# A change to a kernel

A Trainium2 kernel in raw Bass. Each change is traced through the code before it is run; then its result is given, and at the end why.

## The inputs

From the reference program:

~~~python
D_MODEL = 1024
BATCH = 1
SEQ = 1024
DEPTH = 1
CHUNK = 64
N_MIXERS = 2
D_FF = 2816
N_Q_HEADS = 16
N_KV_HEADS = 4
HEAD_DIM = 64
GQA_GROUP = N_Q_HEADS // N_KV_HEADS
Q_DIM = N_Q_HEADS * HEAD_DIM
KV_DIM = N_KV_HEADS * HEAD_DIM
QKV_DIM = Q_DIM + 2 * KV_DIM
WINDOW = 128
WINDOW_CHUNKS = WINDOW // CHUNK
N_PREV_CHUNKS = WINDOW_CHUNKS - 1
KEY_SPAN = WINDOW_CHUNKS * CHUNK
EXPAND = 2
D_INNER = EXPAND * D_MODEL
SSM_HEAD_DIM = 64
SSM_HEADS = D_INNER // SSM_HEAD_DIM
SSM_GROUPS = 8
HEADS_PER_GROUP = SSM_HEADS // SSM_GROUPS
D_STATE = 128
CONV_WIDTH = 4
CONV_DIM = D_INNER + 2 * SSM_GROUPS * D_STATE
IN_PROJ_DIM = D_INNER + CONV_DIM + SSM_HEADS
DT_MIN = 0.001
DT_MAX = 0.1
NORM_EPS = 1e-6
kernel_name = "hybrid_swa_sink_mamba2_macaron"
_drawn_inputs = setup_inputs
def setup_inputs(seed: int = 0) -> dict:
    key = jax.random.key(seed)
    ks = iter(jax.random.split(key, 40))
    n_attn = (DEPTH + N_MIXERS - 1) // N_MIXERS
    n_ssm = (DEPTH + N_MIXERS - 2) // N_MIXERS
    f32 = jnp.float32
    def nrm(shape, fan_in):
        return jax.random.normal(next(ks), shape, f32) * fan_in ** -0.5
    def gain(shape):
        return 1.0 + 0.02 * jax.random.normal(next(ks), shape, f32)
    def small(shape, s=0.01):
        return s * jax.random.normal(next(ks), shape, f32)
    x = jax.random.normal(next(ks), (BATCH, SEQ, D_MODEL), f32)
    u = jax.random.uniform(next(ks), (n_ssm, SSM_HEADS), f32)
    dt0 = jnp.exp(u * (math.log(DT_MAX) - math.log(DT_MIN)) + math.log(DT_MIN))
    dt_bias = dt0 + jnp.log(-jnp.expm1(-dt0))
    a_log = jnp.log(jax.random.uniform(next(ks), (n_ssm, SSM_HEADS), f32, 1.0, 16.0))
    return {
        "x": x,
        "ffn1_norm": gain((DEPTH, D_MODEL)),
        "ffn1_w_gate": nrm((DEPTH, D_MODEL, D_FF), D_MODEL),
        "ffn1_w_up": nrm((DEPTH, D_MODEL, D_FF), D_MODEL),
        "ffn1_w_down": nrm((DEPTH, D_FF, D_MODEL), D_FF),
        "mix_norm": gain((DEPTH, D_MODEL)),
        "ffn2_norm": gain((DEPTH, D_MODEL)),
        "ffn2_w_gate": nrm((DEPTH, D_MODEL, D_FF), D_MODEL),
        "ffn2_w_up": nrm((DEPTH, D_MODEL, D_FF), D_MODEL),
        "ffn2_w_down": nrm((DEPTH, D_FF, D_MODEL), D_FF),
        "attn_w_qkv": nrm((n_attn, D_MODEL, QKV_DIM), D_MODEL),
        "attn_b_qkv": small((n_attn, QKV_DIM)),
        "attn_sinks": small((n_attn, N_Q_HEADS), 0.5),
        "attn_w_o": nrm((n_attn, Q_DIM, D_MODEL), Q_DIM),
        "attn_b_o": small((n_attn, D_MODEL)),
        "ssm_w_in": nrm((n_ssm, D_MODEL, IN_PROJ_DIM), D_MODEL),
        "ssm_conv_w": nrm((n_ssm, CONV_WIDTH, CONV_DIM), CONV_WIDTH),
        "ssm_conv_b": small((n_ssm, CONV_DIM)),
        "ssm_dt_bias": dt_bias,
        "ssm_a_log": a_log,
        "ssm_d": gain((n_ssm, SSM_HEADS)),
        "ssm_norm": gain((n_ssm, D_INNER)),
        "ssm_w_out": nrm((n_ssm, D_INNER, D_MODEL), D_INNER),
        "final_norm": gain((D_MODEL,)),
    }
def setup_inputs(seed=0):
    import zlib
    import numpy as np
    out = dict(_drawn_inputs(seed))
    spreads = {}
    factors = {'ffn1_norm': 6.908,
     'mix_norm': 8.0,
     'ffn2_norm': 21.663,
     'attn_b_qkv': 5.3,
     'attn_sinks': 8.0,
     'attn_b_o': 46.32,
     'final_norm': 8.441}
    for name, (base, spread) in spreads.items():
        noise = np.random.default_rng([zlib.crc32(name.encode()), seed]).standard_normal(out[name].shape)
        drawn = base * np.exp(spread * noise) if base else spread * noise
        out[name] = __import__('jax').numpy.asarray(drawn.astype(out[name].dtype))
    for name, factor in factors.items():
        out[name] = (out[name] * factor).astype(out[name].dtype)
    return out
~~~

## The kernel

This version passes the check below. Parts that the changes do not touch are left out, as marked.

~~~python
from contextlib import ExitStack
import concourse.bass as bass
from concourse import mybir
P = 128
T, D, F = 1024, 1024, 2816
TT, KD = T // P, D // P
HALF = 512
GROUP = 2 * P
GROUPS = F // GROUP
HEADS, KV_HEADS, DH, CHUNK = 16, 4, 64, 64
KV_DIM = KV_HEADS * DH
EPS = 1e-6
RING = 4
TURN_LAG = 3
F32, F32R = mybir.dt.float32, mybir.dt.float32r
ALU, ACT, AX = mybir.AluOpType, mybir.ActivationFunctionType, mybir.AxisListType
DOWN_UNITS = 2 * TT
QKV_UNITS = 4 + 10
O_UNITS = 32
R_FFN1 = 0
R_QKV = R_FFN1 + GROUPS * DOWN_UNITS
R_O = R_QKV + 2 * QKV_UNITS
R_FFN2 = R_O + 2 * O_UNITS
S_FFN1 = 0
S_QKV = S_FFN1 + 6 * GROUPS
S_O = S_QKV + 24
S_FFN2 = S_O + 16
U_FFN1, U_FFN2 = 0, 4 * GROUPS
N_FFN1, N_MIX, N_FFN2, N_FINAL = 0, TT, 2 * TT, 3 * TT
QKV_TILES = [("v", 0, 0), ("v", 1, 0)] + [t for i in range(2)
                                          for t in [("k", i, 0)] + [("q", i, e) for e in range(4)]]
QKV_SLOT = [1, 3, 5]
Q_SLOT = {(0, 0): 4, (0, 1): 0, (1, 0): 2, (1, 1): 4}
SPLIT_AHEAD = [[16], [17], [18], [19, 20], [21], [22], [23], []]
def o_slots(group):
    if group % 2 == 0:
        return 1, 3
    return (0, 5) if group < 4 else (4, 5)
def turn_bank(m):
    return 4 + 2 * (m % 2) if m < N_FFN1 + TT else 2
def qkv_done(n):
    half, j = divmod(n, 12)
    return R_QKV + half * QKV_UNITS + (4 if j < 2 else 4 + j - 1)
def trunk(nc, x, ffn1_norm, ffn1_w_gate, ffn1_w_up, ffn1_w_down, mix_norm, ffn2_norm,
# ... lines 45 to 53 left out
    def sb(name, region, shape, dt=F32, skip=0):
        return nc.alloc_sbuf_tensor_at(name, shape, dt, offset=place[region] + skip)
    x_res = sb("x_res", "x", [P, TT, D])
    hT = sb("hT", "hT", [P, 2, KD, T], F32R)
    w = sb("w", "w", [P, 6, 2, KD * P], F32R)
    w_k = w[:, :, :, :].rearrange("p s v (k c) -> p s v k c", k=KD)
    stage_g = sb("stage_g", "stage_g", [P, KD, GROUP])
    stage_u = sb("stage_u", "stage_u", [P, KD, GROUP])
# ... lines 62 to 68 left out
    norm_w = sb("norm_w", "norm_w", [P, D])
# ... lines 70 to 83 left out
    TOP, NEG_MAX, SINK_ARG, SINK_EXP, SUM = range(5)
# ... lines 85 to 92 left out
    with ctx:
        def sem(name):
            return ctx.enter_context(nc.semaphore(name))
        def bank(name):
            return ctx.enter_context(nc.psum_tensor(name, [P, HALF], F32))
        banks = [bank(f"bank{n}") for n in range(8)]
        x_loaded = [sem(f"x_loaded{t}") for t in range(TT)]
        norm_w_loaded = sem("norm_w_loaded")
        bias_loaded = sem("bias_loaded")
        first_loaded = sem("first_loaded")
# ... lines 103 to 110 left out
        hi_done = sem("hi_done")
        split_done = sem("split_done")
        gate_up_done = sem("gate_up_done")
        gate_up_free = sem("gate_up_free")
        silu_done = sem("silu_done")
        a_hi_done = sem("a_hi_done")
        a_ready = sem("a_ready")
        ring_full = sem("ring_full")
        ring_free = sem("ring_free")
        square_done = sem("square_done")
        var_done = sem("var_done")
        root_done = sem("root_done")
        rstd_done = sem("rstd_done")
        weighted = sem("weighted")
        hn_done = sem("hn_done")
        turned = sem("turned")
        hT_hi_done = sem("hT_hi_done")
        hT_ready = sem("hT_ready")
        dve_step = sem("dve_step")
        b_o_added = sem("b_o_added")
        v_shifted = sem("v_shifted")
        v_zeroed = sem("v_zeroed")
        scores_done = sem("scores_done")
        max_done = sem("max_done")
        exp_done = sem("exp_done")
        probs_zeroed = sem("probs_zeroed")
        inv_done = sem("inv_done")
        probs_ready = sem("probs_ready")
        probs_turned = sem("probs_turned")
        probs_T_hi_done = sem("probs_T_hi_done")
        probs_T_ready = sem("probs_T_ready")
# ... lines 142 to 152 left out
        def _(sp):
            def row_of(vector):
                return vector.rearrange("(o n) -> o n", o=1).broadcast_to([P, D])
            def load_norm(vector, norms_before):
                if norms_before:
                    sp.wait_ge(weighted, norms_before)
                sp.dma_start(norm_w[:, :], row_of(vector)).then_inc(norm_w_loaded, 16)
            def load_gate_up(gate, up, column):
                sp.dma_start(stage_g[:, :, :], gate[:, bass.ds(column, GROUP)].rearrange("(k p) c -> p k c", p=P)
                             ).then_inc(gate_up_loaded, 16)
                sp.dma_start(stage_u[:, :, :], up[:, bass.ds(column, GROUP)].rearrange("(k p) c -> p k c", p=P)
                             ).then_inc(gate_up_loaded, 16)
            def load_down(down, row):
                sp.dma_start(stage_d[:, :, :], down[bass.ds(row, GROUP), :].rearrange("(f p) n -> p f n", p=P)
                             ).then_inc(down_loaded, 16)
            def load_groups(gate, up, down, s0):
                with sp.Fori(0, GROUPS - 1) as i:
                    sp.wait_ge(split_done, i * 6 + (s0 + 4))
                    load_gate_up(gate, up, i * GROUP + GROUP)
                    sp.wait_ge(split_done, i * 6 + (s0 + 6))
                    load_down(down, i * GROUP + GROUP)
            def load_x(t):
                sp.dma_start(x_res[:, t, :], x[t * P:(t + 1) * P, :]).then_inc(x_loaded[t], 16)
            def load_first(f):
                for weights, stage in ((ffn1_w_gate, stage_g), (ffn1_w_up, stage_u)):
                    sp.dma_start(stage[:, :, f * P:(f + 1) * P],
                                 weights[:, f * P:(f + 1) * P].rearrange("(k p) c -> p k c", p=P)
                                 ).then_inc(first_loaded if f == 0 else gate_up_loaded, 16)
            load_x(0)
            load_norm(ffn1_norm, 0)
# ... lines 183 to 195 left out
            with nc.allow_non_contiguous_dma(reason="a few hundred words of biases and sinks"):
                for s in range(2):
                    for i in range(2):
                        sp.dma_start(q_bias[64 * s:64 * s + 64, i, :], bq[s][:, i, :]).then_inc(bias_loaded, 16)
                    sp.dma_start(sink_raw[64 * s:64 * s + 64, :, :, :],
                                 sk[:, s].broadcast_to([64, 2, 2, 2])).then_inc(bias_loaded, 16)
                sp.dma_start(k_bias[:, :], bk).then_inc(bias_loaded, 16)
            sp.dma_start(v_bias[:, :], bv.broadcast_to([P, KV_DIM])).then_inc(bias_loaded, 16)
            load_groups(ffn1_w_gate, ffn1_w_up, ffn1_w_down, S_FFN1)
            load_norm(mix_norm, N_MIX)
            def load_qkv(n):
                sp.wait_ge(split_done, S_QKV - 2 if n < 2 else S_QKV + n - 1)
                kind, i, e = QKV_TILES[n % 12]
                dst = stage_qkv[:, n % 2]
                if kind == "q":
                    for s in range(2):
                        sp.dma_start(dst[:, :, 64 * s:64 * s + 64], wq_view[i, s, e]).then_inc(qkv_loaded[n % 2], 16)
                else:
                    sp.dma_start(dst, (wk_view if kind == "k" else wv_view)[i]).then_inc(qkv_loaded[n % 2], 16)
            def load_wo(m):
                sp.wait_ge(split_done, S_QKV if m < 2 else S_O + m - 1)
                i, e = divmod(m % 8, 4)
                for s in range(2):
                    sp.dma_start(stage_d[64 * s:64 * s + 64, m % 2, :], wo_view[i, s, e]).then_inc(wo_loaded[m % 2], 16)
            for n in range(2):
                load_qkv(n)
            for m in range(2):
                load_wo(m)
            sp.wait_ge(a_ready, U_FFN2)
            sp.dma_start(b_o_row[:, :], row_of(b_o)).then_inc(b_o_loaded, 16)
            for n in range(2, 24):
                load_qkv(n)
            load_norm(ffn2_norm, N_FFN2)
            for m in range(2, 16):
                load_wo(m)
            sp.wait_ge(scores_done, 32)
            load_gate_up(ffn2_w_gate, ffn2_w_up, 0)
            sp.wait_ge(split_done, S_FFN2)
            load_down(ffn2_w_down, 0)
            load_groups(ffn2_w_gate, ffn2_w_up, ffn2_w_down, S_FFN2)
            load_norm(final_norm, N_FINAL)
            for t in range(TT):
                sp.wait_ge(hn_done, N_FINAL + t + 1)
                sp.dma_start(out[t * P:(t + 1) * P, :], hn[:, t % 4, :]).then_inc(stored[t % 4], 16)
            for s in range(4):
                sp.wait_ge(stored[s], 16 * TT // 4)
        @block.gpsimd
        def _(pool):
            pool.memset(ident[:, :], 0.0).then_inc(ident_ready, 1)
            pool.wait_ge(ident_ready, 1)
            pool.affine_select(out=ident[:, :], in_=ident[:, :], compare_op=ALU.not_equal, fill=1.0,
                               base=0, pattern=[[-1, P]], channel_multiplier=1).then_inc(ident_ready, 1)
            def weigh(m):
                t = m % TT
                pool.wait_ge(norm_w_loaded, 16 * (m // TT + 1))
                if 4 <= m < N_FINAL + 4:
                    pool.wait_ge(turned, m - 3)
                pool.tensor_tensor(hn[:, m % 4, :], x_res[:, t, :], norm_w[:, :], ALU.mult).then_inc(weighted, 1)
            for t in range(TT):
                pool.wait_ge(x_loaded[t], 16)
                weigh(N_FFN1 + t)
            for t in range(TT):
                pool.wait_ge(ring_free, RING + R_QKV - 2 * (TT - 1 - t))
                weigh(N_MIX + t)
            pool.wait_ge(b_o_loaded, 16)
            for t in range(TT):
                pool.wait_ge(square_done, N_MIX + t + 1)
                pool.tensor_tensor(x_res[:, t, :], x_res[:, t, :], b_o_row[:, :], ALU.add).then_inc(b_o_added, 1)
            pool.wait_ge(ring_full, R_QKV)
            pool.memset(v_at[0:64, 0, :], 0.0).then_inc(v_zeroed, 1)
            for b in range(32):
                pool.wait_ge(inv_done, b + 1)
                if b in (0, 1, 8, 9):
                    pool.memset(probs[:, b % 4, 0:2, 0:CHUNK], 0.0).then_inc(probs_zeroed, 1)
                    pool.wait_ge(probs_zeroed, b + 1 if b < 8 else b - 5)
                pool.tensor_tensor(probs[:, b % 4], probs[:, b % 4],
                                   soft_inv[:, b % 4, :].rearrange("p (j o) -> p j o", o=1).broadcast_to([P, 4, P]),
                                   ALU.mult).then_inc(probs_ready, 1)
            pool.wait_ge(probs_turned, 32)
            for t in range(4):
                pool.wait_ge(ring_free, RING + R_O + O_UNITS)
                if t == 2:
                    pool.wait_ge(pv_done, 32)
                weigh(N_FFN2 + t)
            for t in range(4, TT):
                pool.wait_ge(ring_free, RING + R_FFN2 - 2 * (TT - 1 - t))
                weigh(N_FFN2 + t)
            for t in range(TT - 2):
                pool.wait_ge(ring_free, RING + R_FFN2 + GROUPS * DOWN_UNITS - 2 * (TT - 1 - t))
                if t >= 4:
                    pool.wait_ge(stored[t % 4], 16)
                weigh(N_FINAL + t)
        @block.tensor
        def _(pe):
            def three_passes(psum, parts, first, last):
                mm = None
                for n, ((w_hi, w_lo), (m_hi, m_lo)) in enumerate(parts):
                    for v, (lhs, rhs) in enumerate(((w_hi, m_hi), (w_hi, m_lo), (w_lo, m_hi))):
                        mm = pe.matmul(psum, lhs, rhs, start=(first and n == 0 and v == 0),
                                       stop=(last and n == len(parts) - 1 and v == 2))
                return mm
            def columns(slot, half, ks):
                return [((w_k[:, slot, 0, k, :], w_k[:, slot, 1, k, :]),
                         (hT[:, 0, k, half * HALF:(half + 1) * HALF], hT[:, 1, k, half * HALF:(half + 1) * HALF]))
                        for k in ks]
            def gate_up(f, half):
                three_passes(banks[2 * half][:, :], columns(f, half, range(KD)), True, True)
                return three_passes(banks[2 * half + 1][:, :], columns(2 + f, half, range(KD)), True, True)
            def turn(m):
                if m in (N_FFN1, N_MIX):
                    pe.wait_ge(ident_ready, 2) if m == N_FFN1 else pe.wait_ge(gate_up_free, 2 + U_FFN2)
                if m == N_FFN2:
                    pe.wait_ge(o_ready, 32)
                if m > N_FFN1 + TT:
                    pe.wait_ge(hT_ready, m)
                elif m >= 2:
                    pe.wait_ge(hT_ready, m - 1)
                pe.wait_ge(hn_done, m + 1)
                for k in range(KD):
                    mm = pe.transpose(banks[turn_bank(m) + k // 4][:, (k % 4) * P:(k % 4 + 1) * P],
                                      hn[:, m % 4, k * P:(k + 1) * P], ident[:, :])
                mm.then_inc(turned, 1)
            def first_gate_up(u0, s0, m0, turns):
                pe.wait_ge(hT_ready, m0 + 4)
                pe.wait_ge(gate_up_free, u0 + 1)
                for n in range(KD):
                    side, k = divmod(2 * n, KD)
                    if n in turns:
                        turn(m0 + turns[n])
                    if k == 0:
                        pe.wait_ge(split_done, s0 + 1 + side)
                    mm = three_passes(banks[side][:, :], columns(2 * side, 0, (k, k + 1)), k == 0, k + 2 == KD)
                mm.then_inc(gate_up_done, 1)
            def gate_up_unit(u0, s0, i, f, half, next_group=0):
                n = i * 4 + (u0 + 4 * next_group + 2 * f + half)
                pe.wait_ge(split_done, i * 6 + (s0 + 6 * next_group + 2 * f + 2))
                pe.wait_ge(gate_up_free, n + 1)
                gate_up(f, half).then_inc(gate_up_done, 1)
            def down_unit(r0, u0, s0, i, t, dh):
                d = 2 * t + dh
                if d == 0:
                    pe.wait_ge(split_done, i * 6 + (s0 + 6))
                if dh == 0 and t % 4 == 0:
                    pe.wait_ge(a_ready, i * 4 + (u0 + 3 + t // 4))
                pe.wait_ge(ring_free, i * DOWN_UNITS + (r0 + d + 1))
                three_passes(banks[4 + (r0 + d) % RING][:, :],
                             [((a_T[:, 0, f, t * P:(t + 1) * P], a_T[:, 1, f, t * P:(t + 1) * P]),
                               (w[:, 4 + f, 0, dh * HALF:(dh + 1) * HALF], w[:, 4 + f, 1, dh * HALF:(dh + 1) * HALF]))
                              for f in range(2)], True, True).then_inc(ring_full, 1)
            def swiglu(r0, u0, s0, m_next):
                with pe.Fori(0, GROUPS - 1) as i:
                    gate_up_unit(u0, s0, i, 0, 1)
                    gate_up_unit(u0, s0, i, 1, 0)
                    gate_up_unit(u0, s0, i, 1, 1)
                    for t in range(TT):
                        for dh in range(2):
                            down_unit(r0, u0, s0, i, t, dh)
                    gate_up_unit(u0, s0, i, 0, 0, next_group=1)
                i = GROUPS - 1
                gate_up_unit(u0, s0, i, 0, 1)
                gate_up_unit(u0, s0, i, 1, 0)
                gate_up_unit(u0, s0, i, 1, 1)
                for t in range(TT):
                    for dh in range(2):
                        down_unit(r0, u0, s0, i, t, dh)
                    if m_next is not None and t >= TURN_LAG:
                        turn(m_next + t - TURN_LAG)
            for t in range(4):
                turn(N_FFN1 + t)
            first_gate_up(U_FFN1, S_FFN1, N_FFN1, {1: 4, 3: 5, 5: 6, 6: 7})
            pe.wait_ge(hT_ready, N_FFN1 + TT)
            swiglu(R_FFN1, U_FFN1, S_FFN1, N_MIX)
            def v_unit(half, j):
                r = R_QKV + half * QKV_UNITS + j
                if j == 0:
                    pe.wait_ge(hT_ready, N_MIX + 4 * half + 4)
                    pe.wait_ge(split_done, S_QKV + 12 * half + 2)
                pe.wait_ge(ring_free, r + 1)
                t = 4 * half + j
                slots = slice(QKV_SLOT[0], QKV_SLOT[1] + 1, QKV_SLOT[1] - QKV_SLOT[0])
                three_passes(banks[4 + r % RING][:, 0:KV_DIM],
                             [((hT[:, 0, k, t * P:(t + 1) * P], hT[:, 1, k, t * P:(t + 1) * P]),
                               (w_k[:, slots, 0, k, :], w_k[:, slots, 1, k, :]))
                              for k in range(KD)], True, True).then_inc(ring_full, 1)
            def qk_unit(half, j, part=None):
                r = R_QKV + half * QKV_UNITS + j + 2
                if part != 1:
                    pe.wait_ge(split_done, S_QKV + 12 * half + j + 1)
                    pe.wait_ge(ring_free, r + 1)
                ks = range(KD) if part is None else range(4 * part, 4 * part + 4)
                mm = three_passes(banks[4 + r % RING][:, :], columns(QKV_SLOT[j % 3], half, ks),
                                  part != 1, part != 0)
                if part != 0:
                    mm.then_inc(ring_full, 1)
            def o_unit(half, n):
                g, rest = divmod(n, 8)
# ... lines 392 to 394 left out
                if rest == 0:
                    pe.wait_ge(split_done, S_O + 2 * (4 * half + g) + 2)
                pe.wait_ge(o_ready, 16 * half + 8 * (g // 2) + 2 * j + 2)
                pe.wait_ge(ring_free, r + 1)
# ... lines 399 to 403 left out
            def scores(u):
                half, i, j = u // 8, u % 8 // 4, u % 4
                pe.wait_ge(ring_free, RING + R_QKV + half * QKV_UNITS + (9 if i == 0 else 14))
                if u >= 1:
                    pe.wait_ge(exp_done, 2 * u)
                for s in range(2):
                    rows = slice(64 * s, 64 * s + 64)
                    for cc in range(2):
                        c = 2 * (4 * half + j) + cc
                        for pair in range(2):
# ... lines 414 to 419 left out
                            else:
                                mm = pe.matmul(banks[s][:, col:col + P], lhs,
                                               k_T[rows, i, 64 * (c - 1):64 * (c + 1)], start=True, stop=True)
                    mm.then_inc(scores_done, 1)
            def turn_probs(u):
                for s in range(2):
                    b = 2 * u + s
                    pe.wait_ge(probs_ready, b + 1)
                    if b >= 2:
                        pe.wait_ge(o_ready, b - 1)
                    else:
                        pe.wait_ge(hT_ready, N_MIX + TT)
                    for block_ in range(4):
                        mm = pe.transpose(banks[2 + s][:, block_ * P:(block_ + 1) * P], probs[:, b % 4, block_, :], ident[:, :])
                    mm.then_inc(probs_turned, 1)
            def times_v(u):
                pe.wait_ge(v_split_done, u + 1)
                for s in range(2):
                    pe.wait_ge(probs_T_ready, 2 * u + s + 1)
                    for cc in range(2):
                        cols = slice(cc * 256, (cc + 1) * 256)
                        mm = three_passes(banks[2 + s][:, cols],
                                          [((v_split[:, 0, cc, :], v_split[:, 1, cc, :]),
                                            (probs_T_hi[:, s, cols], probs_T_lo[:, s, cols]))], True, True)
                    mm.then_inc(pv_done, 1)
            for j in range(4):
                v_unit(0, j)
                if j < TURN_LAG:
                    turn(N_MIX + TT - TURN_LAG + j)
            for j in range(2, 12):
                qk_unit(0, j)
            pe.wait_ge(hT_ready, N_MIX + TT)
            for j in range(4):
                v_unit(1, j)
# ... lines 454 to 486 left out
            first_gate_up(U_FFN2, S_FFN2, N_FFN2, {2: 5, 4: 6, 6: 7})
            pe.wait_ge(hT_ready, N_FFN2 + TT)
            swiglu(R_FFN2, U_FFN2, S_FFN2, None)
        @block.scalar
        def _(act):
            def hi_of(stage, slot_view):
                act.activation(slot_view, stage, ACT.Copy).then_inc(hi_done, 1)
            def hi_gate_up(f):
                hi_of(stage_g[:, :, f * P:(f + 1) * P], w_k[:, f, 0])
                hi_of(stage_u[:, :, f * P:(f + 1) * P], w_k[:, 2 + f, 0])
            def hi_down():
                for f in range(2):
                    hi_of(stage_d[:, f, :], w[:, 4 + f, 0, :])
            def square(m):
                if m >= 4:
                    act.wait_ge(rstd_done, m - 3)
                if m >= 1:
                    act.wait_ge(square_done, m)
                act.activation(junk[:, :], x_res[:, m % TT, :], ACT.Square,
                               accum_out=stat[:, SS, m % 4:m % 4 + 1]).then_inc(square_done, 1)
            def root(m, tiles=1):
                act.wait_ge(var_done, m + tiles)
                act.activation(stat[:, R0, m % 4:m % 4 + tiles], stat[:, RVAR, m % 4:m % 4 + tiles],
                               ACT.Sqrt).then_inc(root_done, tiles)
            def scale(m):
                act.wait_ge(rstd_done, m + 1)
                act.wait_ge(weighted, m + 1)
                act.activation(hn[:, m % 4, :], hn[:, m % 4, :], ACT.Copy,
                               scale=stat[:, RSTD, m % 4:m % 4 + 1]).then_inc(hn_done, 1)
            def norm_back(m):
                t = m % TT
                act.wait_ge(turned, m + 1)
                for q in range(2):
                    act.activation(hT[:, 0, 4 * q:4 * q + 4, t * P:(t + 1) * P],
                                   banks[turn_bank(m) + q][:, :].rearrange("p (k c) -> p k c", k=4), ACT.Copy
                                   ).then_inc(hT_hi_done, 1)
            def hidden(u0, i, f, half):
                n = i * 4 + (u0 + 2 * f + half)
                act.wait_ge(gate_up_done, n + 1)
                act.wait_ge(gate_up_free, n + 1)
                act.activation(silu_g[:, half, :], banks[2 * half][:, :], ACT.Silu).then_inc(silu_done, 1)
                act.wait_ge(gate_up_free, n + 3)
                act.activation(a_T[:, 0, f, half * HALF:(half + 1) * HALF], a_full[:, half, :], ACT.Copy
                               ).then_inc(a_hi_done, 1)
            def swiglu(r0, u0, l0):
                with act.Fori(0, GROUPS - 1) as i:
                    hidden(u0, i, 0, 0)
                    hidden(u0, i, 0, 1)
                    act.wait_ge(gate_up_loaded, i * 32 + 32 * (l0 + 2))
                    hi_gate_up(0)
                    hidden(u0, i, 1, 0)
                    hidden(u0, i, 1, 1)
                    hi_gate_up(1)
                    act.wait_ge(down_loaded, i * 16 + 16 * (l0 + 2))
                    act.wait_ge(ring_full, i * DOWN_UNITS + (r0 + DOWN_UNITS))
                    hi_down()
                for f in range(2):
                    for half in range(2):
                        hidden(u0, GROUPS - 1, f, half)
            act.wait_ge(ring_free, RING)
            act.activation(stat[:, R0, 0:1], stat[:, RSTD, 0:1], ACT.Sqrt)
            for t in range(TT):
                act.wait_ge(x_loaded[t], 16)
                square(N_FFN1 + t)
                if t in (2, 3, 6, 7):
                    norm_back(N_FFN1 + t - 2)
                root(N_FFN1 + t)
                if t == 3:
                    act.wait_ge(first_loaded, 32)
                    hi_of(stage_g[:, :, 0:P], w_k[:, 0, 0])
                    norm_back(N_FFN1 + 2)
                    norm_back(N_FFN1 + 3)
                    hi_of(stage_u[:, :, 0:P], w_k[:, 2, 0])
            norm_back(N_FFN1 + TT - 2)
            act.wait_ge(gate_up_loaded, 32)
            hi_of(stage_g[:, :, P:2 * P], w_k[:, 1, 0])
            norm_back(N_FFN1 + TT - 1)
            hi_of(stage_u[:, :, P:2 * P], w_k[:, 3, 0])
            act.wait_ge(down_loaded, 16)
            hi_down()
            swiglu(R_FFN1, U_FFN1, 0)
            loads = [0, 0]
            def hi_qkv(n):
                loads[n % 2] += 32 if QKV_TILES[n % 12][0] == "q" else 16
                act.wait_ge(qkv_loaded[n % 2], loads[n % 2])
                if n < 3:
                    act.wait_ge(ring_full, R_QKV) if n == 2 else act.wait_ge(gate_up_done, U_FFN2)
                else:
                    act.wait_ge(ring_full, qkv_done(n - 3))
                hi_of(stage_qkv[:, n % 2], w_k[:, QKV_SLOT[n % 3], 0])
            for n in range(2):
                hi_qkv(n)
            for t in range(TT):
                if t >= 1:
                    root(N_MIX + t - 1)
                if t >= TURN_LAG:
                    norm_back(N_MIX + t - TURN_LAG)
# ... lines 584 to 593 left out
            def shift_v(half):
                for t in range(4 * half, 4 * half + 4):
                    act.wait_ge(ring_free, RING + R_QKV + half * QKV_UNITS + t % 4 + 1)
                    act.activation(v_at[64:128, 2 * t, :], v_at[0:64, 2 * t + 1, :], ACT.Copy).then_inc(v_shifted, 1)
                    if t < TT - 1:
                        act.activation(v_at[0:64, 2 * t + 2, :], v_at[64:128, 2 * t + 1, :], ACT.Copy
                                       ).then_inc(v_shifted, 1)
# ... lines 601 to 621 left out
            def take_probs(u):
                for s in range(2):
                    b = 2 * u + s
                    act.wait_ge(probs_turned, b + 1)
                    if b >= 2:
                        act.wait_ge(pv_done, b - 1)
                    else:
                        act.wait_ge(b_o_added, TT)
                    act.activation(probs_T_hi[:, s, :], banks[2 + s][:, :], ACT.Copy).then_inc(probs_T_hi_done, 1)
            def v_hi(u):
                half, i, j = u // 8, u % 8 // 4, u % 4
                t = 4 * half + j
                act.wait_ge(v_shifted, 2 * t + 1)
                if u == 0:
                    act.wait_ge(v_zeroed, 1)
                    act.wait_ge(turned, N_MIX + TT)
                else:
                    act.wait_ge(pv_done, 2 * u)
                act.activation(v_split[:, 0, :, :], v_at[:, 2 * t:2 * t + 2, i * P:(i + 1) * P], ACT.Copy
                               ).then_inc(v_hi_done, 1)
            def take_outputs(u):
                half, i, j = u // 8, u % 8 // 4, u % 4
                t = 4 * half + j
                for s in range(2):
                    b = 2 * u + s
                    rows = slice(64 * s, 64 * s + 64)
                    act.wait_ge(pv_done, b + 1)
                    act.activation(
                        hT[rows, 0, 4 * i:4 * i + 4, t * P:(t + 1) * P].rearrange("p e (c q) -> p e c q", c=2),
                        banks[2 + s][rows, :].rearrange("p (c e q) -> p e c q", c=2, e=4), ACT.Copy
                    ).then_inc(o_hi_done, 1)
            def hi_wo(m):
# ... lines 654 to 658 left out
                elif g == 1:
                    act.wait_ge(scores_done, 16) if slot == 0 else act.wait_ge(ring_full, qkv_done(23))
                elif slot == 4 and g == 5:
                    act.wait_ge(scores_done, 32)
# ... lines 663 to 711 left out
            for t in range(4, TT):
# ... lines 713 to 718 left out
                if t > 4:
                    scale(N_FFN2 + t - 1)
            root(N_FFN2 + TT - 1)
            norm_back(N_FFN2 + 5)
            scale(N_FFN2 + TT - 1)
            norm_back(N_FFN2 + 6)
            norm_back(N_FFN2 + 7)
            act.wait_ge(ring_full, R_O + 8 * 7)
            hi_gate_up(1)
            act.wait_ge(down_loaded, 16 * (GROUPS + 1))
            act.wait_ge(ring_full, R_FFN2)
            hi_down()
            swiglu(R_FFN2, U_FFN2, GROUPS)
            for t in range(TT):
                if t >= 1:
                    root(N_FINAL + t - 1)
                act.wait_ge(ring_free, RING + R_FFN2 + GROUPS * DOWN_UNITS - 2 * (TT - 1 - t))
                square(N_FINAL + t)
                if 1 <= t < TT - 1:
                    scale(N_FINAL + t - 1)
            root(N_FINAL + TT - 1)
        @block.vector
        def _(dve):
            steps = [0]
            def step(ins):
                steps[0] += 1
                ins.then_inc(dve_step, 1)
                dve.wait_ge(dve_step, steps[0])
            def lo_of(n, stage, hi, lo):
                dve.wait_ge(hi_done, n + 1)
                dve.tensor_tensor(lo, stage, hi.bitcast(F32), ALU.subtract).then_inc(split_done, 1)
            def lo_gate_up(n, f):
                lo_of(n, stage_g[:, :, f * P:(f + 1) * P], w_k[:, f, 0], w_k[:, f, 1])
                lo_of(n + 1, stage_u[:, :, f * P:(f + 1) * P], w_k[:, 2 + f, 0], w_k[:, 2 + f, 1])
            def lo_down(n):
                for f in range(2):
                    lo_of(n + f, stage_d[:, f, :], w[:, 4 + f, 0, :], w[:, 4 + f, 1, :])
            def variance(m, tiles=1):
                c = slice(m % 4, m % 4 + tiles)
                dve.wait_ge(square_done, m + tiles)
                step(dve.tensor_scalar(stat[:, VAR, c], stat[:, SS, c], 1.0 / D, EPS, ALU.mult, ALU.add))
                dve.reciprocal(stat[:, RVAR, c], stat[:, VAR, c]).then_inc(var_done, tiles)
            def rstd(m, tiles=1):
                c = slice(m % 4, m % 4 + tiles)
                dve.wait_ge(root_done, m + tiles)
                if tiles == 1:
                    step(dve.scalar_tensor_tensor(out=stat[:, CORR, c], in0=stat[:, R0, c], scalar=stat[:, R0, c],
                                                  in1=stat[:, VAR, c], op0=ALU.mult, op1=ALU.mult))
                else:
                    step(dve.tensor_tensor(stat[:, CORR, c], stat[:, R0, c], stat[:, R0, c], ALU.mult))
                    step(dve.tensor_tensor(stat[:, CORR, c], stat[:, CORR, c], stat[:, VAR, c], ALU.mult))
                step(dve.tensor_scalar(stat[:, CORR, c], stat[:, CORR, c], -0.5, 1.5, ALU.mult, ALU.add))
                dve.tensor_tensor(stat[:, RSTD, c], stat[:, R0, c], stat[:, CORR, c], ALU.mult).then_inc(rstd_done, tiles)
            def scale(m):
                dve.wait_ge(rstd_done, m + 1)
                dve.wait_ge(weighted, m + 1)
                dve.tensor_scalar(hn[:, m % 4, :], hn[:, m % 4, :], stat[:, RSTD, m % 4:m % 4 + 1], None,
                                  ALU.mult).then_inc(hn_done, 1)
            def finish(m):
                t = m % TT
                dve.wait_ge(rstd_done, m + 1)
                dve.wait_ge(norm_w_loaded, 16 * (m // TT + 1))
                if t >= 4:
                    dve.wait_ge(stored[m % 4], 16 * (t // 4))
                dve.scalar_tensor_tensor(out=hn[:, m % 4, :], in0=x_res[:, t, :], scalar=stat[:, RSTD, m % 4:m % 4 + 1],
                                         in1=norm_w[:, :], op0=ALU.mult, op1=ALU.mult).then_inc(hn_done, 1)
            def norm_back(m):
                t = m % TT
                for q in range(2):
                    dve.wait_ge(hT_hi_done, 2 * m + q + 1)
                    ins = dve.tensor_tensor(hT[:, 1, 4 * q:4 * q + 4, t * P:(t + 1) * P],
                                            banks[turn_bank(m) + q][:, :].rearrange("p (k c) -> p k c", k=4),
                                            hT[:, 0, 4 * q:4 * q + 4, t * P:(t + 1) * P].bitcast(F32), ALU.subtract)
                ins.then_inc(hT_ready, 1)
            def hidden(u0, i, f, half):
                n = i * 4 + (u0 + 2 * f + half)
                dve.wait_ge(silu_done, n + 1)
                dve.tensor_tensor(a_full[:, half, :], silu_g[:, half, :], banks[2 * half + 1][:, :], ALU.mult
                                  ).then_inc(gate_up_free, 1)
                dve.wait_ge(a_hi_done, n + 1)
                cols = slice(half * HALF, (half + 1) * HALF)
                dve.tensor_tensor(a_T[:, 1, f, cols], a_full[:, half, :], a_T[:, 0, f, cols].bitcast(F32),
                                  ALU.subtract).then_inc(a_ready, 1)
            def add_to_x(r, bank_, t, dh, factor):
                dve.wait_ge(ring_full, r + 1)
                cols = x_res[:, t, dh * HALF:(dh + 1) * HALF]
                dve.scalar_tensor_tensor(out=cols, in0=banks[4 + bank_][:, :], scalar=factor, in1=cols,
                                         op0=ALU.mult, op1=ALU.add).then_inc(ring_free, 1)
            def add_down(r0, i, t):
                for dh in range(2):
                    add_to_x(i * DOWN_UNITS + (r0 + 2 * t + dh), (r0 + 2 * t + dh) % RING, t, dh, 0.5)
            def swiglu(r0, u0, s0):
                with dve.Fori(0, GROUPS - 1) as i:
                    hidden(u0, i, 0, 0)
                    hidden(u0, i, 0, 1)
                    lo_gate_up(i * 6 + (s0 + 6), 0)
                    hidden(u0, i, 1, 0)
                    hidden(u0, i, 1, 1)
                    add_down(r0, i, 0)
                    add_down(r0, i, 1)
                    lo_gate_up(i * 6 + (s0 + 8), 1)
                    for t in range(2, TT):
                        add_down(r0, i, t)
                    lo_down(i * 6 + (s0 + 10))
                for f in range(2):
                    for half in range(2):
                        hidden(u0, GROUPS - 1, f, half)
            dve.memset(stat[:, RSTD, 0:1], 1.0).then_inc(ring_free, RING)
            dve.memset(stat[:, RSTD, 1:2], 1.0).then_inc(gate_up_free, 2)
            for t in range(TT):
                variance(N_FFN1 + t)
                if t in (2, 3, 6, 7):
                    norm_back(N_FFN1 + t - 2)
                rstd(N_FFN1 + t)
                scale(N_FFN1 + t)
                if t == 3:
                    lo_of(S_FFN1, stage_g[:, :, 0:P], w_k[:, 0, 0], w_k[:, 0, 1])
                    norm_back(N_FFN1 + 2)
                    norm_back(N_FFN1 + 3)
                    lo_of(S_FFN1 + 1, stage_u[:, :, 0:P], w_k[:, 2, 0], w_k[:, 2, 1])
            norm_back(N_FFN1 + TT - 2)
            lo_of(S_FFN1 + 2, stage_g[:, :, P:2 * P], w_k[:, 1, 0], w_k[:, 1, 1])
            norm_back(N_FFN1 + TT - 1)
            lo_of(S_FFN1 + 3, stage_u[:, :, P:2 * P], w_k[:, 3, 0], w_k[:, 3, 1])
            lo_down(S_FFN1 + 4)
            dve.wait_ge(bias_loaded, 8 * 16)
            for cc in range(2):
                dve.tensor_scalar(neg_sink[:, :, :, 2 * cc:2 * cc + 2], sink_raw[:, :, :, :], -1.0, None, ALU.mult
                                  ).then_inc(sink_ready, 1)
            swiglu(R_FFN1, U_FFN1, S_FFN1)
            def lo_qkv(n):
                lo_of(S_QKV + n, stage_qkv[:, n % 2], w_k[:, QKV_SLOT[n % 3], 0], w_k[:, QKV_SLOT[n % 3], 1])
            def take_v(half, j):
                r = R_QKV + half * QKV_UNITS + j
                dve.wait_ge(ring_full, r + 1)
                dve.tensor_tensor(v_at[:, 2 * (4 * half + j) + 1, :], banks[4 + r % RING][:, 0:KV_DIM],
                                  v_bias[:, :], ALU.add).then_inc(ring_free, 1)
            def take_qk(half, j):
                r = R_QKV + half * QKV_UNITS + j + 2
                kind, i, e = QKV_TILES[j]
                dve.wait_ge(ring_full, r + 1)
                src = banks[4 + r % RING][:, :]
                if kind == "k":
                    ins = dve.tensor_scalar(k_T[:, i, half * HALF:(half + 1) * HALF], src, k_bias[:, i:i + 1], None,
                                            ALU.add)
                else:
                    ins = dve.tensor_scalar(q_T[half, i][:, :, e, :], src.rearrange("p (c q) -> p c q", q=CHUNK), q_bias[:, i, e:e + 1], DH ** -0.5,
                                            ALU.add, ALU.mult)
                ins.then_inc(ring_free, 1)
# ... lines 868 to 891 left out
            def maxima(u):
                half, i, j = u // 8, u % 8 // 4, u % 4
                for s in range(2):
                    b = 2 * u + s
                    dve.wait_ge(scores_done, b + 1)
                    step(dve.tensor_reduce(soft[:, TOP, b % 4, :], banks[s][:, :].rearrange("p (j k) -> p j k", j=4),
                                           AX.X, ALU.max, negate=True))
                    step(dve.tensor_tensor(soft[:, NEG_MAX, b % 4, :], soft[:, TOP, b % 4, :], neg_sink[:, i, s, :],
                                           ALU.min))
                    dve.tensor_tensor(soft[:, SINK_ARG, b % 4, :], soft[:, NEG_MAX, b % 4, :], neg_sink[:, i, s, :],
                                      ALU.subtract).then_inc(max_done, 1)
            def inverses(u):
                for s in range(2):
                    b = 2 * u + s
                    dve.wait_ge(exp_done, b + 1)
                    step(dve.tensor_tensor(soft[:, SUM, b % 4, :], soft[:, SUM, b % 4, :], soft[:, SINK_EXP, b % 4, :],
                                           ALU.add))
                    dve.reciprocal(soft_inv[:, b % 4, :], soft[:, SUM, b % 4, :]).then_inc(inv_done, 1)
            def v_lo(u):
                half, i, j = u // 8, u % 8 // 4, u % 4
                t = 4 * half + j
                dve.wait_ge(v_hi_done, u + 1)
                dve.tensor_tensor(v_split[:, 1, :, :], v_at[:, 2 * t:2 * t + 2, i * P:(i + 1) * P],
                                  v_split[:, 0, :, :].bitcast(F32), ALU.subtract).then_inc(v_split_done, 1)
            def take_probs(u):
                for s in range(2):
                    dve.wait_ge(probs_T_hi_done, 2 * u + s + 1)
                    dve.tensor_tensor(probs_T_lo[:, s, :], banks[2 + s][:, :], probs_T_hi[:, s, :].bitcast(F32),
                                      ALU.subtract).then_inc(probs_T_ready, 1)
            def take_outputs(u):
                half, i, j = u // 8, u % 8 // 4, u % 4
                t = 4 * half + j
                for s in range(2):
                    b = 2 * u + s
                    rows = slice(64 * s, 64 * s + 64)
                    dve.wait_ge(o_hi_done, b + 1)
                    def heads(v):
                        return hT[rows, v, 4 * i:4 * i + 4, t * P:(t + 1) * P].rearrange("p e (c q) -> p e c q", c=2)
                    dve.tensor_tensor(heads(1), banks[2 + s][rows, :].rearrange("p (c e q) -> p e c q", c=2, e=4),
                                      heads(0).bitcast(F32), ALU.subtract).then_inc(o_ready, 1)
            def lo_wo(m):
                slot = o_slots(m // 2)[m % 2]
                lo_of(S_O + m, stage_d[:, m % 2, :], w[:, slot, 0, :], w[:, slot, 1, :])
            def add_o(half, n):
                r = R_O + half * O_UNITS + n
                add_to_x(r, r % RING, 4 * half + n % 8 // 2, n % 2, 1.0)
# ... lines 938 to 998 left out
            for t in range(4, TT):
                if t > 4:
                    variance(N_FFN2 + t - 1)
                add_o(1, 16 + 2 * t)
                add_o(1, 17 + 2 * t)
                if t in (4, 7):
                    norm_back(N_FFN2 + (3 if t == 4 else 4))
                if t > 4:
                    rstd(N_FFN2 + t - 1)
            variance(N_FFN2 + TT - 1)
            rstd(N_FFN2 + TT - 1)
            for t in range(5, TT):
                norm_back(N_FFN2 + t)
            lo_gate_up(S_FFN2 + 2, 1)
            lo_down(S_FFN2 + 4)
            swiglu(R_FFN2, U_FFN2, S_FFN2)
            for t in range(TT):
                if t >= 1:
                    variance(N_FINAL + t - 1)
                add_down(R_FFN2, GROUPS - 1, t)
                if t >= 1:
                    rstd(N_FINAL + t - 1)
                if t == TT - 1:
                    finish(N_FINAL + t - 1)
            variance(N_FINAL + TT - 1)
            rstd(N_FINAL + TT - 1)
            finish(N_FINAL + TT - 1)
_SHAPES = {
    "x": [T, D], "ffn1_norm": [D], "ffn1_w_gate": [D, F], "ffn1_w_up": [D, F], "ffn1_w_down": [F, D],
    "mix_norm": [D], "ffn2_norm": [D], "ffn2_w_gate": [D, F], "ffn2_w_up": [D, F], "ffn2_w_down": [F, D],
    "attn_w_qkv": [D, HEADS * DH + 2 * KV_DIM], "attn_b_qkv": [HEADS * DH + 2 * KV_DIM], "attn_sinks": [HEADS],
    "attn_w_o": [HEADS * DH, D], "attn_b_o": [D], "final_norm": [D],
}
def kernel(**inputs):
    import numpy as np
    import concourse.bacc as bacc
    from concourse.bass_utils import run_bass_kernel_spmd
    nc = bacc.Bacc("TRN2", target_bir_lowering=False, num_devices=1,
                   dynamic_dma_scratch_size=8192)
    arrays, args = {}, []
    for name, shape in _SHAPES.items():
        arrays[f"in_{name}"] = np.ascontiguousarray(inputs[name]).reshape(shape)
        args.append(nc.dram_tensor(f"in_{name}", shape, F32, kind="ExternalInput").ap())
    args.append(nc.dram_tensor("out_dram", [T, D], F32, kind="ExternalOutput").ap())
# ... lines 1043 to 1046 left out
~~~

## The check

Each version is built for the chip and then run in the instruction-level simulator with its race detector on. The run must end, and the outputs must be finite and agree with the reference within bounds. A version can fail by a data race, a semaphore race, a deadlock, NaN or inf, wrong values, a read of memory that it has not written, or a refusal by the build. The simulator fills memory that was never written with NaN and refuses most reads of bytes that still belong to an earlier tile.

## Change 1, to the kernel above

~~~diff
--- before.py
+++ after.py
@@ -280,7 +280,7 @@
             for t in range(4, TT):
                 pool.wait_ge(ring_free, RING + R_FFN2 - 2 * (TT - 1 - t))
                 weigh(N_FFN2 + t)
-            for t in range(TT - 2):
+            for t in range(TT - 1):
                 pool.wait_ge(ring_free, RING + R_FFN2 + GROUPS * DOWN_UNITS - 2 * (TT - 1 - t))
                 if t >= 4:
                     pool.wait_ge(stored[t % 4], 16)
@@ -360,9 +360,29 @@
                         down_unit(r0, u0, s0, i, t, dh)
                     if m_next is not None and t >= TURN_LAG:
                         turn(m_next + t - TURN_LAG)
-            for t in range(4):
+            for t in range(3):
                 turn(N_FFN1 + t)
-            first_gate_up(U_FFN1, S_FFN1, N_FFN1, {1: 4, 3: 5, 5: 6, 6: 7})
+            pe.wait_ge(gate_up_free, U_FFN1 + 1)
+            for part in range(2):
+                cols = slice(256 * part, 256 * part + 256)
+                pe.wait_ge(hT_ready, N_FFN1 + 2 * part + 2)
+                pe.wait_ge(split_done, S_FFN1 + 1)
+                for k0 in (0, 4):
+                    if part == 0 and k0 == 4:
+                        turn(N_FFN1 + 3)
+                    three_passes(banks[0][:, cols],
+                                 [((w_k[:, 0, 0, k, :], w_k[:, 0, 1, k, :]), (hT[:, 0, k, cols], hT[:, 1, k, cols]))
+                                  for k in range(k0, k0 + 4)], k0 == 0, k0 == 4)
+            pe.wait_ge(split_done, S_FFN1 + 2)
+            for k in range(0, KD, 2):
+                if k == 4:
+                    turn(N_FFN1 + 4)
+                if k == 6:
+                    turn(N_FFN1 + 5)
+                mm = three_passes(banks[1][:, :], columns(2, 0, (k, k + 1)), k == 0, k + 2 == KD)
+            mm.then_inc(gate_up_done, 1)
+            turn(N_FFN1 + 6)
+            turn(N_FFN1 + 7)
             pe.wait_ge(hT_ready, N_FFN1 + TT)
             swiglu(R_FFN1, U_FFN1, S_FFN1, N_MIX)
             def v_unit(half, j):
@@ -545,19 +565,23 @@
                         hidden(u0, GROUPS - 1, f, half)
             act.wait_ge(ring_free, RING)
             act.activation(stat[:, R0, 0:1], stat[:, RSTD, 0:1], ACT.Sqrt)
-            for t in range(TT):
+            for t in range(4):
                 act.wait_ge(x_loaded[t], 16)
                 square(N_FFN1 + t)
-                if t in (2, 3, 6, 7):
+                if t >= 2:
                     norm_back(N_FFN1 + t - 2)
                 root(N_FFN1 + t)
-                if t == 3:
-                    act.wait_ge(first_loaded, 32)
-                    hi_of(stage_g[:, :, 0:P], w_k[:, 0, 0])
-                    norm_back(N_FFN1 + 2)
-                    norm_back(N_FFN1 + 3)
-                    hi_of(stage_u[:, :, 0:P], w_k[:, 2, 0])
-            norm_back(N_FFN1 + TT - 2)
+            act.wait_ge(first_loaded, 32)
+            hi_of(stage_g[:, :, 0:P], w_k[:, 0, 0])
+            norm_back(N_FFN1 + 2)
+            norm_back(N_FFN1 + 3)
+            hi_of(stage_u[:, :, 0:P], w_k[:, 2, 0])
+            for t in range(4, TT):
+                act.wait_ge(x_loaded[t], 16)
+                square(N_FFN1 + t)
+            root(N_FFN1 + 4, 4)
+            for t in range(4, TT - 1):
+                norm_back(N_FFN1 + t)
             act.wait_ge(gate_up_loaded, 32)
             hi_of(stage_g[:, :, P:2 * P], w_k[:, 1, 0])
             norm_back(N_FFN1 + TT - 1)
@@ -737,6 +761,7 @@
                 if 1 <= t < TT - 1:
                     scale(N_FINAL + t - 1)
             root(N_FINAL + TT - 1)
+            scale(N_FINAL + TT - 2)
         @block.vector
         def _(dve):
             steps = [0]
@@ -825,18 +850,23 @@
                         hidden(u0, GROUPS - 1, f, half)
             dve.memset(stat[:, RSTD, 0:1], 1.0).then_inc(ring_free, RING)
             dve.memset(stat[:, RSTD, 1:2], 1.0).then_inc(gate_up_free, 2)
-            for t in range(TT):
+            for t in range(4):
                 variance(N_FFN1 + t)
-                if t in (2, 3, 6, 7):
+                if t >= 2:
                     norm_back(N_FFN1 + t - 2)
+                if t == 3:
+                    lo_of(S_FFN1, stage_g[:, :, 0:P], w_k[:, 0, 0], w_k[:, 0, 1])
                 rstd(N_FFN1 + t)
                 scale(N_FFN1 + t)
-                if t == 3:
-                    lo_of(S_FFN1, stage_g[:, :, 0:P], w_k[:, 0, 0], w_k[:, 0, 1])
-                    norm_back(N_FFN1 + 2)
-                    norm_back(N_FFN1 + 3)
-                    lo_of(S_FFN1 + 1, stage_u[:, :, 0:P], w_k[:, 2, 0], w_k[:, 2, 1])
-            norm_back(N_FFN1 + TT - 2)
+            norm_back(N_FFN1 + 2)
+            norm_back(N_FFN1 + 3)
+            lo_of(S_FFN1 + 1, stage_u[:, :, 0:P], w_k[:, 2, 0], w_k[:, 2, 1])
+            variance(N_FFN1 + 4, 4)
+            rstd(N_FFN1 + 4, 4)
+            scale(N_FFN1 + 4)
+            for t in range(5, TT):
+                scale(N_FFN1 + t)
+                norm_back(N_FFN1 + t - 1)
             lo_of(S_FFN1 + 2, stage_g[:, :, P:2 * P], w_k[:, 1, 0], w_k[:, 1, 1])
             norm_back(N_FFN1 + TT - 1)
             lo_of(S_FFN1 + 3, stage_u[:, :, P:2 * P], w_k[:, 3, 0], w_k[:, 3, 1])
@@ -1018,8 +1048,6 @@
                 add_down(R_FFN2, GROUPS - 1, t)
                 if t >= 1:
                     rstd(N_FINAL + t - 1)
-                if t == TT - 1:
-                    finish(N_FINAL + t - 1)
             variance(N_FINAL + TT - 1)
             rstd(N_FINAL + TT - 1)
             finish(N_FINAL + TT - 1)
~~~

### Trace

1. The hunks, in order.
 - Pool: the final weigh loop runs `range(TT - 1)`, adding `weigh(30)` (hn slot 2, x_res tile 6, `weighted`, `stored[2]`).
 - PE: the opening `turn` loop is 3 long. `first_gate_up` for FFN1 is replaced by inline code: bank 0 in two column halves, bank 1 whole, with turns 3 to 5 interleaved and turns 6 and 7 after them (banks 4 to 7).
 - ACT start: squares 0 to 3 come with roots, squares 4 to 7 share one `root(4, 4)`, and the norm_backs move.
 - ACT end: adds `scale(N_FINAL + TT - 2)`, which is scale(30), after `root(31)`; touches `hn_done` and hn slot 2.
 - DVE start: the first lo_of moves ahead of rstd(3); `variance(4, 4)` and `rstd(4, 4)` are batched; scales and norm_backs are reordered.
 - DVE end: removes `finish(30)`.

2. Bank 0 in halves. Part 0 writes columns 0:256 and reads hT columns 0:256, tiles 0 and 1, after `hT_ready >= 2`. Part 1 uses 256:512, tiles 2 and 3, after `hT_ready >= 4`. Does part 1's start matmul harm part 0? The Trainium skill's PSUM page says a first_mm clears the written bits of the whole 2 KiB bank but leaves the data. Part 0's k 4..7 are already issued before part 1 starts, so nothing accumulates there again. `turn(3)` falls inside part 0's group but goes to banks 6 and 7. This closes on `k0 == 0, k0 == 4`.

3. Could the PE's new order block? Turns 0, 1, 2 need hn_done 1, 2, 3, and turn(2) needs hT_ready 1. DVE at t=2 runs norm_back(0), which needs hT_hi_done 2; ACT issues norm_back(0) after square(2), before root(2). DVE's rstd(2) then needs root_done 3, and ACT's root(2) needs var_done 3, given by variance(2) earlier. At t=3 DVE runs variance(3), norm_back(1), lo_of(0) needing hi_done 1. ACT reaches that hi_of after root(3), which needs only var_done 4, and after `first_loaded` 32. None of these needs rstd(3). The loads are issued in left-out SP lines; no printed line ties them to rstd(3).

4. Continuing: rstd(3) and scale(3) give hn_done 4. PE part 0 has hT_ready 2 and split_done 1, so it reaches turn(3), which needs hT_ready 2 and hn_done 4. ACT norm_back(2) needs turned 3 and norm_back(3) needs turned 4; both arrive. DVE norm_back(2), (3) give hT_ready 4, and part 1 proceeds. ACT's hi_of for u gives hi_done 2, lo_of gives split_done 2, and bank 1 starts. `columns(2, 0, ...)` names slot 2, the up weights, as before.

5. Tiles 4 to 7. ACT squares 4..7 need rstd_done 1..4, all met. `variance(4, 4)` needs square_done 8 and gives var_done 8; root(4,4) gives root_done 8; `rstd(4, 4)` gives rstd_done 8. Pool's weigh(4..7) need turned 1..4. scale(4) gives hn_done 5, and turn(4) at k==4 needs that and hT_ready 3. DVE then runs scale(5), norm_back(4), where ACT's norm_back(4) needs turned 5. PE turn(5) needs hT_ready 4 and hn_done 6. After scale(6) and norm_back(5), turn(6) needs hT_ready 5 and hn_done 7; turn(7) needs hT_ready 6 and hn_done 8. ACT norm_back(6) needs turned 7, then hi_of g, then norm_back(7) needs turned 8. DVE matches: norm_back(6), lo_of(2), norm_back(7), lo_of(3). No cycle appears.

6. Are the shared stat columns safe with four at once? c is 0:4. SS[3] is rewritten by square(7) after rstd_done 4. RVAR is rewritten after DVE has seen root_done 4 in rstd(3). R0 is rewritten by ACT after var_done 8, and ACT also saw rstd_done 4 in square(7), so rstd(3)'s reads of R0 are over. Within the batched rstd, each CORR write goes through `step`, and scale(4) waits on rstd_done. Turn banks: turn(m) still waits hT_ready m-1, so norm_back(m-2) has left its pair. hT columns written by norm_back(4) and up start at 512, outside the 0:512 read by bank 1's matmuls. The first `gate_up_done` still rides on the last bank 1 matmul, and matmuls complete in program order.

7. The tail, Pool side. For t=6, `weigh(30)` waits ring_free to the final count minus 2, so both halves of x_res tile 6 are updated. `stored[2] >= 16` says tile 2's store has left hn slot 2. norm_w_loaded 64 is waited for, and weighted becomes 31. The write into slot 2 is ordered after its previous user.

8. The tail, ACT and DVE. ACT at t=6 ends with scale(29). At t=7 it does root(30) and square(31), then root(31), and now scale(30). scale(30) waits `rstd_done >= 31` and `weighted >= 31`, both reached, so it does not hang. It reads what weigh(30) wrote, and RSTD column 2 belongs to m=30. The data it computes is right.

9. Who raises hn_done to 31? SP has `sp.wait_ge(hn_done, N_FINAL + t + 1)`, so tile 6 (slot 2) is stored at 31 and tile 7 (slot 3) at 32. Increment sources are now ACT scale(30) and DVE finish(31). Is finish(31) ordered after scale(30)? Its waits are rstd_done 32, norm_w_loaded 64 and `stored[3]` at 16. rstd_done 32 comes from DVE's rstd(31), whose wait is root_done 32. ACT raises that in root(31), the instruction before scale(30). `stored[3]` at 16 is the store of tile 3. None of them reaches scale(30).

10. The old order for comparison: finish(30) needed rstd_done 31, hence root(30), which stands after scale(29) on ACT; then finish(31) followed finish(30) on DVE. Every increment near the end was chained. Now, after root(31), ACT has scale(30) over 1024 elements and DVE has four short ops and then finish(31) over 1024 elements. The likely timing has ACT first, but no semaphore enforces it. If finish(31) lands first, hn_done is 31 and SP stores slot 2 before scale(30) is complete, so unnormalised or half-scaled rows go out.

11. Could the other half of the pair be saved by the wait for 32? Tile 7's store at 32 needs both increments, so it is sound. Only the wait for 31 is ambiguous: either of two unordered increments can meet it. The resulting unordered access is the DMA read of hn slot 2 against ACT's write, a consequence of that same ambiguous count.

12. Weighing: the opening rewrite closes in every place traced. The left-out first loads are the only unseen dependency there, and the verdict does not use them. The fault is in the tail: scale(30) on ACT and finish(31) on DVE both increment hn_done with nothing between them, while SP waits for the value between. It exists on every schedule as a missing order, though values may well be right in a nominal run. A semaphore race on hn_done is forecast, with a data race on hn slot 2 as the other name it could get.

Verdict before the run: it fails with a semaphore race (chance of passing: 5 in 100).

### Result

The version failed with a semaphore race.

~~~text
SemaphoreRace: SP (I-301) waits for semaphore $138 hn_done >= 31, which can be met by Activation (I-5100) (incremented it to 31) and also by DVE (I-6610) (incremented it to 32): on hardware the wait may pass after either.
~~~

## Trying a fix

Step 9 found it: SP's `hn_done >= 31` (I-301) is tile 6's store, I-5100 is ACT's scale(30) and I-6610 is DVE's finish(31). The repair can order the second increment after the first; waiting in DVE directly before finish(31) leaves ACT's scale(30) in place.

~~~diff
--- before.py
+++ after.py
@@ -1051,4 +1051,5 @@
             variance(N_FINAL + TT - 1)
             rstd(N_FINAL + TT - 1)
+            dve.wait_ge(hn_done, N_FINAL + TT - 1)
             finish(N_FINAL + TT - 1)
 _SHAPES = {
~~~

DVE waits for 31, which only ACT's scales have supplied by then, so finish(31) raises 32 afterwards and SP's wait for 31 has one meaning. No cycle appears: scale(30) needs rstd_done 31 and weighted 31, and Pool's weigh(30) needs stored[2] at 16, all reached without finish(31). The remaining risk is a fault in the rewritten opening that this message hid; its waits, stat columns and column halves of bank 0 recount cleanly. Chance of passing: 92 in 100.

The patched version passed the check.

The run confirms that the order removes the reported race, and the version, not run on a chip, passes with the rewritten opening. The patch cures the fault but orders more than the data need: `finish(31)` writes hn slot 3, yet now waits for `scale(30)` on slot 2, so that overlap is given up. "only ACT's scales have supplied" is false: DVE's `scale(N_FFN1 + t)` raised the first eight counts. The wait in DVE is not the only place to mend: by the code, a semaphore of its own for `finish(31)`, waited for by SP before tile 7's store, would leave `scale(30)` as the only source of 31.

## Why change 1 failed

The rule comes from the message: an increment that a wait does not count, but by which the wait can also be met, must be ordered after the wait or after the increments that the wait counts. `finish(31)` was ordered after neither SP's wait for 31 nor `scale(30)`. Before the change `finish(30)` and `finish(31)` both ran on DVE, and `finish(30)` stood behind `root(30)`, after `scale(29)` on ACT's FIFO; that chain protected SP's wait. By the code a chip is exposed too (not run): the DMA may read hn slot 2 while `scale(30)` is pending or writing.

The trace in hindsight. The forecast was right, by the real cause. Step 9 decided it, by listing the waits of `finish(31)`. Step 10 has one false count: "DVE has four short ops". With `tiles == 1`, `rstd(31)` after its wait is three: `scalar_tensor_tensor`, `tensor_scalar`, `tensor_tensor`. The conclusion stands.

The hn slot 2 data race named in steps 11 and 12 has no way in the patched version, since `finish(31)` starts only at `hn_done` 31 and `scale(30)` must supply that count. The failing result settled the ambiguous wait; the patched version's pass covers the opening rewrite, together with the left-out first loads of step 3.

To carry over. When one of several increments of a counting semaphore moves to another engine, list the increments still outstanding at each wait value and find what orders each one that the wait does not count, either after that wait or after the increments it counts; here `root(31)` ordered only what stood before it on ACT, not `scale(30)` after it.
